# A change to a kernel

A Trainium2 kernel in Tile for eight cores. Each change is traced through the code before it is run; then its result is given, and at the end why.

## The inputs

From the reference program:

~~~python
D_MODEL = 1024
BATCH = 1
SEQ = 1024
DEPTH = 1
SB_HEADS = 8
SB_HEAD_DIM = 64
SB_WIDTH = SB_HEADS * SB_HEAD_DIM
Q_BLOCK = 128
DN_HEADS = 4
DN_HEAD_DIM = 128
DN_WIDTH = DN_HEADS * DN_HEAD_DIM
CONV_K = 4
CHUNK = 64
N_EXPERTS = 16
N_GROUPS = 4
EXPERTS_PER_GROUP = N_EXPERTS // N_GROUPS
TOP_K = 2
D_EXPERT = 512
ROUTE_BLOCK = 128
DEEPNORM_ALPHA = (2 * DEPTH) ** 0.25
DEEPNORM_BETA = (8 * DEPTH) ** -0.25
LN_EPS = 1e-5
NORM_EPS = 1e-6
PROJ_SPLITS = (SB_WIDTH, SB_WIDTH, SB_WIDTH, DN_WIDTH, DN_WIDTH, DN_WIDTH, DN_WIDTH, DN_HEADS, DN_HEADS, D_MODEL, D_MODEL)
VALUE_COLS = (2, 5)
PROJ_WIDTH = sum(PROJ_SPLITS)
kernel_name = "stickbreak_gdn_gated_hybrid_moe"
_drawn_inputs = setup_float32
def setup_float32(seed: int = 0) -> dict:
    key = jax.random.key(0)
    ks = jax.random.split(key, 20)
    f32 = jnp.float32
    L, D, E, F = DEPTH, D_MODEL, N_EXPERTS, D_EXPERT
    nrm = lambda k, shape: jax.random.normal(k, shape, f32)
    x = nrm(ks[0], (BATCH, SEQ, D))
    col_scale = jnp.concatenate([jnp.full((wd,), DEEPNORM_BETA if i in VALUE_COLS else 1.0, f32) for i, wd in enumerate(PROJ_SPLITS)])
    w_in = nrm(ks[1], (L, D, PROJ_WIDTH)) * (D ** -0.5) * col_scale
    conv_w = nrm(ks[2], (L, CONV_K, 3 * DN_WIDTH)) * (CONV_K ** -0.5)
    a_log = jnp.log(jax.random.uniform(ks[3], (L, DN_HEADS), f32, 1.0, 16.0))
    dt = jnp.exp(jax.random.uniform(ks[4], (L, DN_HEADS), f32, math.log(1e-3), math.log(1e-1)))
    dt_bias = dt + jnp.log(-jnp.expm1(-dt))
    onorm_g = 1.0 + 0.02 * nrm(ks[5], (L, DN_HEAD_DIM))
    w_br_a = nrm(ks[6], (L, SB_WIDTH, D)) * (SB_WIDTH ** -0.5) * DEEPNORM_BETA
    w_br_b = nrm(ks[7], (L, DN_WIDTH, D)) * (DN_WIDTH ** -0.5) * DEEPNORM_BETA
    w_o = nrm(ks[8], (L, D, D)) * (D ** -0.5) * DEEPNORM_BETA
    ln1_g = 1.0 + 0.02 * nrm(ks[9], (L, D))
    ln1_b = 0.01 * nrm(ks[10], (L, D))
    w_router = nrm(ks[11], (D, E)) * (D ** -0.5)
    router_bias = 0.01 * nrm(ks[12], (E,))
    w_gate = nrm(ks[13], (L, E, D, F)) * (D ** -0.5) * DEEPNORM_BETA
    w_up = nrm(ks[14], (L, E, D, F)) * (D ** -0.5) * DEEPNORM_BETA
    w_down = nrm(ks[15], (L, E, F, D)) * (F ** -0.5) * DEEPNORM_BETA
    ln2_g = 1.0 + 0.02 * nrm(ks[16], (L, D))
    ln2_b = 0.01 * nrm(ks[17], (L, D))
    return {"x": x, "w_in": w_in, "conv_w": conv_w, "a_log": a_log, "dt_bias": dt_bias, "onorm_g": onorm_g, "w_br_a": w_br_a, "w_br_b": w_br_b, "w_o": w_o, "ln1_g": ln1_g, "ln1_b": ln1_b, "w_router": w_router, "router_bias": router_bias, "w_gate": w_gate, "w_up": w_up, "w_down": w_down, "ln2_g": ln2_g, "ln2_b": ln2_b}
def setup_float32(seed=0):
    import zlib
    import numpy as np
    out = dict(_drawn_inputs(seed))
    spreads = {}
    factors = {'onorm_g': 28.582, 'ln1_b': 4.713, 'router_bias': 3.047, 'ln2_g': 8.167, 'ln2_b': 16.442}
    for name, (base, spread) in spreads.items():
        noise = np.random.default_rng([zlib.crc32(name.encode()), seed]).standard_normal(out[name].shape)
        drawn = base * np.exp(spread * noise) if base else spread * noise
        out[name] = __import__('jax').numpy.asarray(drawn.astype(out[name].dtype))
    for name, factor in factors.items():
        out[name] = (out[name] * factor).astype(out[name].dtype)
    return out
def setup_inputs():
    return {k: jnp.asarray(v).astype(jnp.bfloat16) for k, v in setup_float32(0).items()}
~~~

## The kernel

This version passes the check below. Parts that the changes do not touch are left out, as marked.

~~~python
import numpy as np
import ml_dtypes
import concourse.bass as bass
from concourse import mybir
from concourse.libnrt import PhysicalAddress, fabric_of
from concourse.kernels.custom_comms.mesh import tile_mesh_allgather_device, tile_mesh_alltoall_device
G8 = [list(range(8))]
BF = mybir.dt.bfloat16
F32 = mybir.dt.float32
ACT = mybir.ActivationFunctionType
OP = mybir.AluOpType
AX = mybir.AxisListType
ALPHA = 2.0 ** 0.25
ALPHA_HI = float(np.float32(ALPHA).astype(ml_dtypes.bfloat16))
ALPHA_LO = ALPHA - ALPHA_HI
PHYS = {PhysicalAddress.from_phys(i).to_logical(): i for i in range(128)}
LN_EPS = 1e-5
NORM_EPS = 1e-6
SL = 16
NDYN = 16 * SL
LIM = NDYN
BIG = 1e30
def input_shard_spec():
    return {}
def _consts():
    i = np.arange(128)
    r, c = i[:, None], i[None, :]
    mats = [np.eye(128)]
    for b in (1, 2, 4, 8, 16, 32, 64):
# ... lines 30 to 52 left out
def kernel(tc, ins, outs):
    nc = tc.nc
    V, S, PE, PO, SP = nc.vector, nc.scalar, nc.tensor, nc.gpsimd, nc.sync
# ... lines 56 to 65 left out
    def chip_core(arm, q):
        return PhysicalAddress.from_phys(PHYS[arm.logical - arm.logical % 8 + q])
    def engines_between(a_, b_):
        return fab.reachable_engines(a_.rid, a_.se_id, b_.rid, b_.se_id)
    def point_to_point(dst, sends, arrivals):
        with tc.collective(replica_groups=G8, shared_outs=[dst], sems=1, alternate_barrier_sems=True) as cc:
            for arm in tc.SwitchCoreId([mybir.EngineType.Pool], n=128):
                r = arm.logical % 8
                me = chip_core(arm, r)
                out_ = sends(r)
                if not out_:
                    cc.wait_entry_barrier(synchronizes=[dst])
                for q, d_, s_ in out_:
                    to = chip_core(arm, q)
                    cc.remote_dma(d_, s_, remote_sem=cc.sems[0], pid=to.pnc, routing_id=to.rid, dma_engine_mask=engines_between(me, to))
                frm = arrivals(r)
                if frm:
                    cc.wait_inc(cc.sems[0], sum(bin(engines_between(chip_core(arm, q), me)).count("1") for q in frm), acquire=[dst], expected_ns=1200)
    def bc(ap, shape, axis):
        return ap.unsqueeze(axis).to_broadcast(shape)
    cst = tc.alloc_tile_pool(name="cst", bufs=1)
    wp = tc.alloc_tile_pool(name="wp", bufs=1)
    ps = tc.alloc_tile_pool(name="ps", bufs=1, space=bass.MemoryType.PSUM)
    p1 = tc.alloc_tile_pool(name="p1", bufs=1)
    cyc = {"mode": 0, "n": 0}
    def bank(kind):
        if kind == "res0":
            return {"tag": "pg", "bufs": 1}
        if kind == "res1":
            return {"tag": "ps", "bufs": 4}
        if cyc["mode"] == 0:
            return {"tag": kind, "bufs": {"ps": 4, "pa": 3, "pg": 1}[kind]}
        cyc["n"] += 1
        if cyc["n"] % 2:
            return {"tag": "ps", "bufs": 4}
        return {"tag": "pa", "bufs": 3}
    def psf(shape, kind="ps"):
        return ps.tile(shape, F32, name="psf", **bank(kind))
    def psb(shape, kind="ps"):
        return ps.tile(shape, BF, name="psb", **bank(kind))
    def psa(shape):
        return psf(shape, "pa")
    def psba(shape):
        return psb(shape, "pa")
    def psg(shape):
        return psf(shape, "pg")
    def keep_warm(n, src):
        pw_ = psf([128, 512])
        for _ in range(n):
            PE.matmul(pw_[:], src[:, 0:128], src, start=True, stop=True)
    wz = cst.tile([128, 512], BF, name="wz")
    V.memset(wz[:], 0.0)
    keep_warm(9, wz[:])
    cb = cst.tile([128, 14, 128], BF, name="cb")
    S.dma_start(out=cb[:, 0, :], in_=cb_d[:, 0:128])
    NCF = cf_np.shape[1]
    cf = cst.tile([128, NCF], F32, name="cf")
    S.dma_start(out=cf[:], in_=cf_d[:])
    uincl, bigup = cf[:, 0:128], cf[:, 128:256]
    iota16, btab = cf[:, 384:400], cf[:, 400:402]
    mhalf, jtab, ktab, thr = cf[:, 402:418], cf[:, 434:450], cf[:, 450:457], cf[:, 458:474]
    wba = p1.tile([128, 8, 8], BF, name="wba")
    S.dma_start(out=wba[:], in_=w_in[:, :, 3584:3592])
    al = cst.tile([128, 2, 4], BF, name="al")
# ... lines 130 to 133 left out
    SP_ = SP.dma_start
    spid = nc.scalar.partition_id()
    sb_ = spid % 2
    pid = nc.sync.partition_id()
    sg = pid // 2
    b = pid % 2
    x2 = p1.tile([128, 8, 1040], BF, name="x2")
    xh, xq = x2[:, :, 0:528], x2[:, :, 528:1040]
    xa = []
    for i in range(4):
        t = p1.tile([128, 1024], BF, name="xn", tag="xn", bufs=4)
        SP_(out=t[:], in_=x_in[bass.ds(b * 512 + 128 * i, 128), :])
        xa.append(t)
    hal = p1.tile([4, 1024], BF, name="hal")
    SP_(out=hal[:], in_=x_in[bass.ds(b * 508, 4), :])
    wd = [None] * 3
    cw = p1.tile([128, 3, 4], BF, name="cw")
    def load_wd(j):
        t = p1.tile([128, 8, 128], BF, name=f"wdn{j}")
        SP_(out=t[:], in_=w_in[:, :, bass.ds(sg * 128 + 1536 + 512 * j, 128)])
        wd[j] = t
        SP_(out=cw[:, j, :], in_=ins["conv_w"][0].rearrange("t c -> c t")[bass.ds(sg * 128 + 512 * j, 128), :])
    load_wd(1)
    wqk = p1.tile([128, 8, 2, 64], BF, name="wqk")
    wva = p1.tile([128, 8, 64], BF, name="wva")
    for j in range(2):
        SP_(out=wqk[:, :, j, :], in_=w_in[:, :, bass.ds(pid * 64 + 512 * j, 64)])
    SP_(out=cb[:, 1:14, :], in_=cb_d[:].rearrange("p (a b) -> p a b", b=128)[:, 1:14, :])
    SP_(out=wva[:], in_=w_in[:, :, bass.ds(pid * 64 + 1024, 64)])
    load_wd(2)
    for i in range(2):
        SP.dma_start_transpose(out=xq[:, :, 256 * i:256 + 256 * i], in_=x_in[bass.ds(b * -512 + 512 + 256 * i, 256), :])
    load_wd(0)
    xo = cst.tile([128, 1024], BF, name="xo")
    SP_(out=xo[:], in_=x_in[bass.ds(pid * 128, 128), :])
    og = cst.tile([128, 1], BF, name="og")
    SP_(out=og[:], in_=ins["onorm_g"][:, :].rearrange("o d -> d o"))
    wgs = []
    def load_gate(q):
        c0 = 3072 if q == 0 else 3592 + 512 * (q - 1)
        t = wp.tile([128, 8, 512], BF, name="wgt", tag="wg", bufs=3)
        SP_(out=t[:], in_=w_in[:, :, c0:c0 + 512])
        wgs.append(t)
    wbr, lnp = [None, None], []
    def load_br(j):
        t = wp.tile([128, 4, 1024], BF, name=f"wbr{j}")
        SP_(out=t[:], in_=ins[("w_br_a", "w_br_b")[j]][0].rearrange("(k p) c -> p k c", p=128))
        wbr[j] = t
# ... lines 182 to 185 left out
    wo = wp.tile([128, 8, 1024], BF, name="wo")
    for h in range(2):
        SP_(out=wo[:, 4 * h:4 * h + 4, :], in_=ins["w_o"][0].rearrange("(k p) c -> p k c", p=128)[:, 4 * h:4 * h + 4, :])
    for nm in ("ln1_g", "ln1_b", "ln2_g", "ln2_b"):
        t = cst.tile([128, 1024], BF, name=nm)
        SP_(out=t[:], in_=ins[nm][:, :].to_broadcast([128, 1024]))
        lnp.append(t)
    wr = cst.tile([128, 8, 16], BF, name="wr")
    SP_(out=wr[:], in_=ins["w_router"][:, :].rearrange("(k p) c -> p k c", p=128))
    rb = cst.tile([128, 16], BF, name="rb")
# ... lines 196 to 198 left out
    ones = cst.tile([128, 1], BF, name="ones")
    PO.memset(ones[:], 1.0)
    onef = cst.tile([128, 1], F32, name="onef")
    PO.memset(onef[:], 1.0)
    csum = cst.tile([128, 17], F32, name="csum")
    PO.memset(csum[:, 0:1], 0.0)
    jown = cst.tile([1, 2], F32, name="jown")
    V.tensor_copy(jown[:], jtab[0:1, :].rearrange("p (d r) -> p d r", r=8)[:, :, bass.ds(vpid, 1)].rearrange("p d o -> p (d o)"))
    zeros = cst.tile([128, 1], F32, name="zeros")
    PO.memset(zeros[:], 0.0)
    bm = cst.tile([128, 1], F32, name="bm")
    V.tensor_copy(bm[:], btab[:, bass.ds(vb, 1)])
    qa = p1.tile([64, 1024], BF, name="qa")
    ka = p1.tile([64, 1024], BF, name="ka")
    va = p1.tile([128, 8, 64], BF, name="va")
    oa_s = cst.tile([128, 8, 64], BF, name="oa_s")
    oa_r = cst.tile([128, 8, 64], BF, name="oa_r")
    srecv = cst.tile([128, 128], BF, name="srecv")
    ob_s = cst.tile([128, 4, 128], BF, name="ob_s")
    ob_r = cst.tile([128, 4, 128], BF, name="ob_r")
    sg_t = cst.tile([128, 16, 128], BF, name="sgt")
    sz = cst.tile([128, 4, 128], BF, name="sz")
    def xpose(src, dst, eng):
        pt = psb([128, 8, 128])
        for k in range(8):
            PE.transpose(pt[:, k, :], src[:, k * 128:(k + 1) * 128], ident)
        if eng is V:
            V.tensor_copy(dst, pt[:])
        else:
            S.copy(dst, pt[:])
# ... lines 229 to 231 left out
    def gdn():
# ... lines 233 to 235 left out
        for k in range(8):
            PE.transpose(ph[:, k, :], hal[0:4, k * 128:(k + 1) * 128], ident[0:4, 0:4])
        V.tensor_scalar(xh[:, :, 12:16], ph[:], bm[:], None, OP.mult)
        p_ba = psf([128, 4, 8])
        for t in range(4):
            for k in range(8):
                PE.matmul(p_ba[:, t, :], xh[:, k, 16 + 128 * t:144 + 128 * t], wba[:, k, :], start=(k == 0), stop=(k == 7))
        ba = p1.tile([128, 4, 8], F32, name="ba")
        V.tensor_copy(ba[:], p_ba[:])
        bsel = p1.tile([128, 4], F32, name="bsel")
        asel = p1.tile([128, 4], F32, name="asel")
        alg = p1.tile([128, 2], F32, name="alg")
# ... lines 248 to 250 left out
        g = p1.tile([128, 4], F32, name="g")
        S.activation(g[:], asel[:], ACT.Softplus, bias=alg[:, 1:2])
        ea = p1.tile([128, 1], F32, name="ea")
        S.activation(ea[:], alg[:, 0:1], ACT.Exp)
        eb = p1.tile([128, 4], F32, name="eb")
        S.activation(eb[:], bsel[:], ACT.Exp, scale=-1.0)
        V.tensor_scalar(g[:], g[:], ea[:], -1.0, OP.mult, OP.mult)
        gb = p1.tile([128, 4, 128], F32, name="gb", tag="f2k", bufs=2)
        V.tensor_copy(gb[:], bc(g[:], [128, 4, 128], 2))
        dg = p1.tile([128, 12, 128], BF, name="dg")
        def proj(j):
            ub = p1.tile([128, 516], BF, name="ub", tag="ub", bufs=2)
            for h in range(2):
                pu = psf([128, 258])
                for k in range(8):
                    PE.matmul(pu[:], wd[j][:, k, :], xh[:, k, 12 + 258 * h:270 + 258 * h], start=(k == 0), stop=(k == 7))
                if h == 0:
                    V.tensor_copy(ub[:, 0:258], pu[:])
                else:
                    S.copy(ub[:, 258:516], pu[:])
            return ub
        def conv(j, ub):
            pc = psf([128, 512])
            for q in range(4):
                PE.matmul(pc[:], dg[:, 4 * j + q, :], ub[:, 1 + q:513 + q], start=(q == 0), stop=(q == 3))
            th = p1.tile([128, 512], BF, name="th", tag="th", bufs=2)
            S.activation(th[:], pc[:], ACT.Tanh, scale=0.5)
            c = p1.tile([128, 512], BF, name=f"cv{j}")
            V.scalar_tensor_tensor(c[:], th[:], 1.0, pc[:], OP.add, OP.mult)
            return c
        def taps(j, eng):
            eng.tensor_tensor(dg[:, 4 * j:4 * j + 4, :], bc(ident, [128, 4, 128], 1), bc(cw[:, j, :], [128, 4, 128], 2), OP.mult)
# ... lines 283 to 287 left out
        gc = p1.tile([128, 4], F32, name="gc")
# ... lines 289 to 294 left out
        beta = p1.tile([128, 4], F32, name="beta")
        V.tensor_scalar(eb[:], eb[:], 1.0, None, OP.add)
        V.reciprocal(beta[:], eb[:])
        nbeta = p1.tile([128, 4], F32, name="nbeta")
        V.tensor_scalar(nbeta[:], beta[:], -1.0, None, OP.mult)
        hbeta = p1.tile([128, 4], F32, name="hbeta")
        V.tensor_scalar(hbeta[:], beta[:], 0.5, None, OP.mult)
        tm = p1.tile([128, 4, 128], F32, name="tm", tag="f2k", bufs=2)
        V.tensor_tensor(tm[:], p_G[:], bc(bigup, [128, 4, 128], 1), OP.add)
        gl = p1.tile([128, 4], F32, name="gl")
        V.tensor_copy(gl[:], p_G[:, :, 127])
        gam = p1.tile([128, 4, 128], BF, name="gam")
        for t in range(4):
            S.activation(gam[:, t, :], tm[:, t, :], ACT.Exp, bias=gc[:, t:t + 1], scale=-1.0)
        ebc = p1.tile([128, 4, 128], BF, name="ebc")
        S.activation(ebc[:], p_G[:], ACT.Exp)
        gmb = p1.tile([128, 4, 128], BF, name="gmb")
        PO.tensor_tensor(gmb[:], gam[:], bc(nbeta[:], [128, 4, 128], 2), OP.mult)
        sqk = p1.tile([128, 512], BF, name="sqk")
        V.tensor_tensor(sqk[:], kTr[:], kTr[:], OP.mult)
# ... lines 315 to 320 left out
        rk2 = p1.tile([128, 4], F32, name="rk2")
        sse = p1.tile([128, 4], F32, name="sse")
        V.tensor_scalar(sse[:], p_ss[:], 4 * NORM_EPS, None, OP.add)
        V.reciprocal(rk2[:], sse[:])
        rk = p1.tile([128, 4], F32, name="rk")
        PO.tensor_tensor(rk[:], sse[:], mhalf[:, 0:4], OP.pow)
        An = p1.tile([128, 4, 128], BF, name="An")
        for t in range(4):
            V.scalar_tensor_tensor(An[:, t, :], pkk[:, t, :], rk2[:, t:t + 1], gmb[:, t, :], OP.mult, OP.mult)
        yield
        egc = p1.tile([128, 4], F32, name="egc")
        S.activation(egc[:], gc[:], ACT.Exp)
        egl = p1.tile([128, 4], F32, name="egl")
        S.activation(egl[:], gl[:], ACT.Exp)
        edec = p1.tile([128, 4], F32, name="edec")
        V.tensor_tensor(edec[:], gl[:], gc[:], OP.subtract)
        S.activation(edec[:], edec[:], ACT.Exp)
        AM = []
        def masks(l):
            a = p1.tile([128, 4, 128], BF, name=f"AM{l}")
            eng = V if l < 3 else PO
            eng.tensor_tensor(a[:], An[:], bc(cb[:, 1 + l, :], [128, 4, 128], 1), OP.mult)
            AM.append(a)
        masks(0)
        NG = 2
        TG = 4 // NG
        D, E = [], []
        for gi in range(NG):
            sl = slice(gi * TG, gi * TG + TG)
            d = p1.tile([128, TG, 128], BF, name="D", tag=f"D{gi}", bufs=2)
            V.tensor_tensor(d[:], AM[0][:, sl, :], bc(ident, [128, TG, 128], 1), OP.add)
            pe_ = psb([128, TG, 128])
            for t in range(TG):
                PE.transpose(pe_[:, t, :], d[:, t, :], ident)
            e = p1.tile([128, TG, 128], BF, name="E", tag=f"E{gi}", bufs=2)
# ... lines 356 to 358 left out
        for l in range(1, 7):
            masks(l)
        yield
        late = {}
        X = p1.tile([128, 4, 256], BF, name="X")
        KQ = p1.tile([128, 4, 256], BF, name="KQ")
        qd = p1.tile([128, 4, 128], BF, name="qd")
        epq = p1.tile([128, 4], F32, name="epq")
        def prep_k():
            skb = p1.tile([128, 4], F32, name="skb")
            V.tensor_tensor(skb[:], rk2[:], egc[:], OP.mult)
            V.tensor_tensor(skb[:], skb[:], beta[:], OP.mult)
            kp = psb([128, 4, 128])
            for t in range(4):
                PE.transpose(kp[:, t, :], kTr[:, 128 * t:128 * t + 128], ident)
            V.tensor_tensor(X[:, :, 128:256], kp[:], bc(skb[:], [128, 4, 128], 2), OP.mult)
            V.tensor_tensor(KQ[:, :, 0:128], kp[:], bc(edec[:], [128, 4, 128], 2), OP.mult)
        def prep_v():
            vT = conv(2, late["v"])
            sv = p1.tile([128, 4], F32, name="sv")
            PO.tensor_tensor(sv[:], rk[:], hbeta[:], OP.mult)
            vp = psb([128, 4, 128])
            for t in range(4):
                PE.transpose(vp[:, t, :], vT[:, 128 * t:128 * t + 128], ident)
            V.tensor_tensor(X[:, :, 0:128], vp[:], bc(sv[:], [128, 4, 128], 2), OP.mult)
        def prep_q():
            qT = late["qT"] = conv(0, late["q"])
            gT = psb([128, 4, 128])
            for t in range(4):
                PE.transpose(gT[:, t, :], gam[:, t, :], ident)
            gTs = p1.tile([128, 4, 128], BF, name="gTs")
            S.copy(gTs[:], gT[:])
            pkq = psf([128, 4, 128])
            for t in range(4):
                PE.matmul(pkq[:, t, :], kTr[:, 128 * t:128 * t + 128], qT[:, 128 * t:128 * t + 128], start=True, stop=True)
            V.tensor_tensor(KQ[:, :, 128:256], pkq[:], gTs[:], OP.mult)
            PO.tensor_tensor(qd[:], qT[:].rearrange("p (t c) -> p t c", t=4), ebc[:], OP.mult)
        def prep_rq():
            qT = late["qT"]
            sqq = p1.tile([128, 512], BF, name="sqq")
            V.tensor_tensor(sqq[:], qT[:], qT[:], OP.mult)
            p_sq = psf([128, 4])
            for t in range(4):
                PE.matmul(p_sq[:, t:t + 1], sqq[:, 128 * t:128 * t + 128], ones[:], start=True, stop=True)
            V.tensor_scalar(epq[:], p_sq[:], 128.0 * NORM_EPS, 512.0 * NORM_EPS * NORM_EPS, OP.mult, OP.add)
        def proj_v():
            taps(2, PO)
            late["v"] = proj(2)
        def proj_q():
            taps(0, PO)
            late["q"] = proj(0)
        preps = {1: (proj_v,), 2: (prep_v, prep_k), 3: (proj_q,), 4: (prep_q,), 5: (prep_rq,)}
        for l in range(1, 7):
            zs = []
            for gi in range(NG):
# ... lines 414 to 416 left out
                z = p1.tile([128, TG, 128], BF, name="Z", tag=f"Z{gi}", bufs=2)
# ... lines 418 to 420 left out
            for gi in range(NG):
# ... lines 422 to 429 left out
                e = p1.tile([128, TG, 128], BF, name="E", tag=f"E{gi}", bufs=2)
                S.copy(e[:], ped[:, 0])
                if l < 6:
                    d = p1.tile([128, TG, 128], BF, name="D", tag=f"D{gi}", bufs=2)
                    V.tensor_tensor(d[:], ped[:, 1], D[gi][:], OP.add)
                    D[gi] = d
                E[gi] = e
# ... lines 437 to 440 left out
        UW = p1.tile([128, 4, 256], BF, name="UW")
        MT = p1.tile([128, 4, 128], BF, name="MT")
        Qe = p1.tile([128, 4, 128], BF, name="Qe")
# ... lines 444 to 455 left out
        for gi in range(NG):
# ... lines 457 to 463 left out
            pms.append(pm)
        st = None
        SL_ = []
        for t in range(4):
            pS = psf([128, 128])
            if st is not None:
                PE.matmul(pS[:], MT[:, t, :], st, start=True, stop=False)
            PE.matmul(pS[:], KQ[:, t, 0:128], UW[:, t, 0:128], start=(st is None), stop=True)
            s_ = p1.tile([128, 128], BF, name="Sst", tag="Sst0", bufs=4)
            V.tensor_copy(s_[:], pS[:])
# ... lines 474 to 483 left out
        Mn = p1.tile([128, 3, 128], BF, name="Mn")
# ... lines 485 to 491 left out
        ol = p1.tile([128, 4, 128], F32, name="ol", tag="f2k", bufs=2)
        V.tensor_copy(ol[:], p_o[:])
        yield
        W = p1.tile([128, 4, 128], BF, name="W")
# ... lines 496 to 504 left out
        oss = p1.tile([128, 4], F32, name="oss")
        orn = p1.tile([128, 4], F32, name="orn")
        osum = p1.tile([128, 4, 128], F32, name="osum", tag="f2k", bufs=2)
        for t in (0, 2):
            V.tensor_tensor(osum[:, t:t + 2, :], pc[:, t:t + 2, :], ol[:, t:t + 2, :], OP.add)
        junk = p1.tile([128, 2, 128], BF, name="junk")
        for t in range(4):
            if t < 2:
                S.activation(junk[:, t, :], osum[:, t, :], ACT.Square, accum_out=oss[:, t:t + 1])
            else:
                V.scalar_tensor_tensor(ol[:, t, :], osum[:, t, :], 1.0, osum[:, t, :], OP.mult, OP.mult, accum_out=oss[:, t:t + 1])
        V.scalar_tensor_tensor(oss[:], oss[:], 1.0 / 128, epq[:], OP.mult, OP.add)
        PO.tensor_tensor(orn[:], oss[:], mhalf[:, 0:4], OP.pow)
        for t in range(4):
            if t < 2:
                S.activation(ob_s[:, t, :], osum[:, t, :], ACT.Copy, scale=orn[:, t:t + 1])
            else:
                V.tensor_scalar(ob_s[:, t, :], osum[:, t, :], orn[:, t:t + 1], None, OP.mult)
        yield
    def att_proj():
# ... lines 525 to 537 left out
    def pieces(n):
        r = []
        hi = n
        while hi > 0:
            lo = max(0, hi - 512)
            r.append((lo, hi))
            hi = lo
        return r
    def att():
        keeps, As, ATs = {}, {}, {}
        def stA(i):
            n = 128 * (i + 1)
            kp_ = p1.tile([128, 1024], F32, name="keep", tag="keep", bufs=2)
            keeps[i] = kp_
            for lo, hi in pieces(n):
                pz = psa([128, 512])
                PE.matmul(pz[:, 0:hi - lo], qa[:, 128 * i:128 * i + 128], ka[:, lo:hi], start=True, stop=True)
                S.activation(kp_[:, lo:hi], pz[:, 0:hi - lo], ACT.Sigmoid, scale=-0.125)
                if hi == n:
                    PO.affine_select(out=kp_[:, n - 128:n], in_=kp_[:, n - 128:n], pattern=[[-1, 128]], compare_op=OP.is_gt, fill=1.0, base=0, channel_multiplier=1)
                yield
        def stB(i):
            n = 128 * (i + 1)
            P = p1.tile([128, 1025], F32, name="P", tag="P", bufs=2)
            a = p1.tile([128, 1024], BF, name="a", tag="a", bufs=2)
            As[i] = a
            PO.memset(P[:, n:n + 1], 1.0)
            for lo, hi in pieces(n):
                V.tensor_tensor_scan(P[:, lo:hi][:, ::-1], keeps[i][:, lo:hi][:, ::-1], zeros[:].to_broadcast([128, hi - lo]), 1.0 if hi == n else P[:, hi:hi + 1], OP.mult, OP.add)
                PO.tensor_tensor(a[:, lo:hi], P[:, lo + 1:hi + 1], P[:, lo:hi], OP.subtract)
                yield
        def stC(i):
            pt = psba([128, 8, 128])
            for s in range(i, -1, -1):
                PE.transpose(pt[:, s, :], As[i][:, 128 * s:128 * s + 128], ident)
            aT = p1.tile([128, 8, 128], BF, name="aT", tag="aT", bufs=2)
            ATs[i] = aT
            S.copy(aT[:, 0:i + 1, :], pt[:, 0:i + 1, :])
            yield
        def stD(i):
            po = psa([128, 64])
            for s in range(i + 1):
                PE.matmul(po[:], ATs[i][:, s, :], va[:, s, :], start=(s == 0), stop=(s == i))
            S.copy(oa_s[:, i, :], po[:])
            yield
        order = list(range(7, -1, -1))
        for j in range(len(order) + 1):
            if j < len(order):
                yield from stA(order[j])
            if j > 0:
                yield from stC(order[j - 1])
            if j < len(order):
                yield from stB(order[j])
            if j > 0:
                yield from stD(order[j - 1])
    def gates():
        xoT = cst.tile([128, 8, 128], BF, name="xoT")
        V.tensor_copy(xoT[:], x2[:, :, bass.ds((vpid + vhalf) % 2 * 512 + vpid % 4 * 128 + 16, 128)])
        ogf = cst.tile([128, 1], F32, name="ogf")
        V.tensor_scalar(ogf[:], og[:], 0.5, None, OP.mult)
        yield
        for q in range(5):
            pg = psg([128, 4, 128]) if q < 4 else psa([128, 4, 128])
            for m in range(4):
                for k in range(8):
                    PE.matmul(pg[:, m, :], wgs[q][:, k, 128 * m:128 * m + 128], xoT[:, k, :], start=(k == 0), stop=(k == 7))
                    if k == 3 or (k == 7 and m < 3):
                        yield
            if q == 0:
                S.activation(sz[:], pg[:], ACT.Tanh, scale=0.5)
                V.scalar_tensor_tensor(sz[:], sz[:], 1.0, pg[:], OP.add, OP.mult)
                V.tensor_scalar(sz[:], sz[:], ogf[:], None, OP.mult)
            else:
                S.activation(sg_t[:, 4 * q - 4:4 * q, :], pg[:], ACT.Sigmoid)
            yield
    def step(gen, n=1):
        for _ in range(n):
            if next(gen, 1) == 1:
                return False
        return True
    G, AP_, AT, GA = gdn(), att_proj(), att(), gates()
    step(G, 2)
    step(AP_, 2)
    step(G, 1)
    step(G, 1)
    step(AP_, 2)
    live = True
    k = 0
    step(GA, 1)
    while live:
        with tc.high_priority():
            live = step(G)
        step(AT, 1 + (k % 3 != 2))
        k += 1
    point_to_point(ob_r[:], lambda r: [(r % 2 * 4 + t, ob_r[:, r // 2, :], ob_s[:, t, :]) for t in range(4)], lambda r: [2 * h + r // 4 for h in range(4)])
    while step(AT):
        pass
    tile_mesh_alltoall_device(tc, oa_r[:], oa_s[:], replica_groups=G8, stream="a")
    while step(GA):
        pass
    warm = cst.tile([128, 1], F32, name="warm")
    S.activation(warm[:], sg_t[:, 15, 127:128], ACT.Exp)
    p1.release()
    cyc["mode"] = 1
    p2 = tc.alloc_tile_pool(name="p2", bufs=1, reuse_waits="tile")
    wge, wue, wde = [], [], []
    for e in range(2):
        gu = p2.tile([128, 2, 8, 512], BF, name=f"wgu{e}")
        a_, b_ = gu[:, 0], gu[:, 1]
        c_ = p2.tile([128, 4, 1024], BF, name=f"wde{e}")
        for w_ in (a_, b_, c_):
            PO.tensor_copy(w_[0:1, 0, 0:1], ob_r[0:1, 0, 0:1])
        SP.dma_start(out=a_[:], in_=ins["w_gate"][0][bass.ds(pid * 2 + e, 1), :, :].rearrange("o (k p) c -> p (o k) c", p=128))
        SP.dma_start(out=b_[:], in_=ins["w_up"][0][bass.ds(pid * 2 + e, 1), :, :].rearrange("o (k p) c -> p (o k) c", p=128))
        SP.dma_start(out=c_[:], in_=ins["w_down"][0][bass.ds(pid * 2 + e, 1), :, :].rearrange("o (k p) c -> p (o k) c", p=128))
        wge.append(a_)
        wue.append(b_)
        wde.append(c_)
    def residual(src, dst, start):
        for h in range(2):
            PE.matmul(dst[h][:], cb[:, 9, :], src[:, 512 * h:512 * h + 512], start=start, stop=False)
            PE.matmul(dst[h][:], cb[:, 10, :], src[:, 512 * h:512 * h + 512], start=False, stop=False)
    def res_banks():
        return [psf([128, 512], "res0"), psf([128, 512], "res1")]
    m1 = p2.tile([128, 8, 128], BF, name="m1")
    m2 = p2.tile([128, 8, 128], BF, name="m2")
    oaT = p2.tile([128, 4, 128], BF, name="oaT")
    obT = p2.tile([128, 4, 128], BF, name="obT")
    def branch_a(h):
        pa = psf([128, 4, 128])
        for m in range(4):
            for k in range(4):
                PE.matmul(pa[:, m, :], wbr[0][:, k, 512 * h + 128 * m:512 * h + 128 * m + 128], oaT[:, k, :], start=(k == 0), stop=(k == 3))
        V.tensor_tensor(m1[:, 4 * h:4 * h + 4, :], pa[:], sg_t[:, 4 * h:4 * h + 4, :], OP.mult)
    def branch_b(q):
        pb = psf([128, 2, 128])
        for m in range(2):
            c0 = 256 * q + 128 * m
            for k in range(4):
                PE.matmul(pb[:, m, :], wbr[1][:, k, c0:c0 + 128], obT[:, k, :], start=(k == 0), stop=(k == 3))
        m2q = m2[:, 2 * q:2 * q + 2, :]
        V.tensor_tensor(m2q, pb[:], sg_t[:, 8 + 2 * q:10 + 2 * q, :], OP.mult)
        V.tensor_tensor(m2q, m2q, m1[:, 2 * q:2 * q + 2, :], OP.add)
    def wo_part(ks, hs=(0, 1)):
        for h in hs:
            for k in ks:
                PE.matmul(pmx[h][:], m2[:, k, :], wo[:, k, 512 * h:512 * h + 512], start=False, stop=(k == 7))
    with tc.manual_schedule(engines={mybir.EngineType.PE, V.engine}):
        pt = psb([128, 4, 128])
        for k in range(4):
            PE.transpose(pt[:, k, :], oa_r[:, 2 * k:2 * k + 2, :].rearrange("p a b -> p (a b)"), ident)
        V.tensor_copy(oaT[:], pt[:])
        pmx = res_banks()
        residual(xo, pmx, True)
        branch_a(0)
        pt = psb([128, 4, 128])
        for k in range(4):
            PE.transpose(pt[:, k, :], ob_r[:, k, :], ident)
        V.tensor_tensor(obT[:], pt[:], sz[:], OP.mult)
        branch_a(1)
        branch_b(0)
        branch_b(1)
        branch_b(2)
        wo_part((0, 1))
        branch_b(3)
        wo_part((2, 3, 4, 5))
        wo_part((6, 7), (0,))
        wo_part((6, 7), (1,))
        keep_warm(14, m2[:, 0:4, :].rearrange("p a b -> p (a b)"))
    def layer_norm(psums, gt, bt, out):
        st = p2.tile([128, 2, 6], F32, name="st", tag="st", bufs=1)
        for h in range(2):
            V.bn_stats(st[:, h, :], psums[h][:])
        mv = p2.tile([128, 2], F32, name="mv", tag="mv", bufs=1)
        V.bn_aggr(mv[:], st[:].rearrange("p a b -> p (a b)"))
        rs = p2.tile([128, 2], F32, name="rs", tag="rs", bufs=1)
        V.tensor_scalar(rs[:, 0:1], mv[:, 1:2], LN_EPS, None, OP.add)
        PO.tensor_tensor(rs[:, 0:1], rs[:, 0:1], mhalf[:, 0:1], OP.pow)
        V.tensor_scalar(rs[:, 1:2], mv[:, 0:1], -1.0, None, OP.mult)
        t_ = p2.tile([128, 1024], BF, name="lnt", tag="lnt", bufs=1)
        h0, h1 = slice(0, 512), slice(512, 1024)
        S.activation(t_[:, h1], psums[1][:], ACT.Identity, bias=rs[:, 1:2])
        V.scalar_tensor_tensor(t_[:, h0], psums[0][:], mv[:, 0:1], gt[:, h0], OP.subtract, OP.mult)
        V.tensor_tensor(t_[:, h1], t_[:, h1], gt[:, h1], OP.mult)
        V.tensor_scalar(t_[:, h0], t_[:, h0], rs[:, 0:1], None, OP.mult)
        S.activation(t_[:, h1], t_[:, h1], ACT.Copy, scale=rs[:, 0:1])
        V.tensor_tensor(out[:, h0], t_[:, h0], bt[:, h0], OP.add)
        V.tensor_tensor(out[:, h1], t_[:, h1], bt[:, h1], OP.add)
    hh = p2.tile([128, 1024], BF, name="hh")
    layer_norm(pmx, lnp[0], lnp[1], hh)
    hT = p2.tile([128, 8, 128], BF, name="hT")
    for h in range(2):
        pt = psb([128, 4, 128])
        for k in range(4):
            PE.transpose(pt[:, k, :], hh[:, 512 * h + 128 * k:512 * h + 128 * k + 128], ident)
        S.copy(hT[:, 4 * h:4 * h + 4, :], pt[:])
    pl = psf([128, 16])
    for k in range(8):
        PE.matmul(pl[:], hT[:, k, :], wr[:, k, :], start=(k == 0), stop=(k == 7))
    keep_warm(14, hT[:, 4:8, :].rearrange("p a b -> p (a b)"))
    def sm(name, n=16, dt=F32):
        return p2.tile([128, n], dt, name=name)
    nmx, ex, pr, sel = sm("nmx", 1), sm("ex"), sm("pr"), sm("sel")
    V.tensor_reduce(nmx[:], pl[:], AX.X, OP.max, negate=True)
    se = sm("se", 1)
    S.activation(ex[:], pl[:], ACT.Exp, bias=nmx[:], accum_out=se[:])
    S.activation(warm[:], ex[:, 0:1], ACT.Silu)
    V.reciprocal(se[:], se[:])
    V.scalar_tensor_tensor(sel[:], ex[:], se[:], rb[:], OP.mult, OP.add)
    def ranks(v, ngrp, out):
        d = p2.tile([128, ngrp, 4, 4], F32, name="rkd", tag=f"rkd{ngrp}")
        vj = v.rearrange("p (g j) -> p g j", j=4).unsqueeze(2).to_broadcast([128, ngrp, 4, 4])
        vi = v.rearrange("p (g i) -> p g i", i=4).unsqueeze(3).to_broadcast([128, ngrp, 4, 4])
        V.tensor_tensor(d[:], vj, vi, OP.subtract)
        V.tensor_tensor(d[:].rearrange("p g i j -> p g (i j)"), d[:].rearrange("p g i j -> p g (i j)"), thr.unsqueeze(1).to_broadcast([128, ngrp, 16]), OP.is_gt)
        V.tensor_reduce(out, d[:].rearrange("p g i j -> p (g i) j"), AX.X, OP.add)
    rk1, ins_, gsc, rk2, gsel = sm("rk1"), sm("ins_"), sm("gsc", 4), sm("rk2", 4), sm("gsel", 4)
    ranks(sel[:], 4, rk1[:])
    V.scalar_tensor_tensor(ins_[:], rk1[:], 2.0, sel[:], OP.is_lt, OP.mult)
    V.tensor_reduce(gsc[:], ins_[:].rearrange("p (g i) -> p g i", i=4), AX.X, OP.add)
    ranks(gsc[:], 1, rk2[:])
    V.tensor_scalar(gsel[:], rk2[:], 1.0, None, OP.is_lt)
    M = sm("M", 16, BF)
    V.scalar_tensor_tensor(M[:].rearrange("p (g i) -> p g i", i=4), rk1[:].rearrange("p (g i) -> p g i", i=4), 2.0, bc(gsel[:], [128, 4, 4], 2), OP.is_lt, OP.mult)
    pcn = psf([128, 16])
    PE.matmul(pcn[:], cb[:, 11, :], M[:], start=True, stop=True)
    pp = psf([128, 16])
    PE.matmul(pp[:], ustrict, M[:], start=True, stop=True)
    cnt_s = p2.tile([128, 16], BF, name="cnt_s")
    S.copy(cnt_s[:], pcn[:])
    cnt_r = p2.tile([128, 8, 16], BF, name="cnt_r")
    xrs = [p2.tile([128, 8, 8 * SL], BF, name=f"xr{i}") for i in range(4)]
    cd_block = tc.collective(replica_groups=G8, shared_outs=[cnt_r[:]] + [t[:] for t in xrs], sems=5, stream="d")
    cd = cd_block.__enter__()
    cd.remote_dma_broadcast_einops(cnt_r[:], cnt_s[:], remote_sem=cd.sems[4], repeat="R p f -> S p R f")
    cd.wait_inc(cd.sems[4], 16, acquire=[cnt_r[:]])
    pq_ = sm("pq_")
    V.scalar_tensor_tensor(pq_[:], pp[:], -1000.0, M[:], OP.add, OP.mult)
    PH = p2.tile([128, 2, 8, SL], BF, name="PH")
    shp = [128, 2, 8, SL]
    V.tensor_tensor(PH[:], iota16.unsqueeze(1).unsqueeze(1).to_broadcast(shp), pq_[:].rearrange("p (r e) -> p e r", e=2).unsqueeze(3).to_broadcast(shp), OP.is_equal)
    ovm, posp = sm("ovm"), sm("posp")
    V.scalar_tensor_tensor(ovm[:], pp[:], SL - 0.5, M[:], OP.is_gt, OP.mult)
    V.tensor_scalar(posp[:], pp[:], 1.0 - SL, None, OP.add)
    wt, sw = sm("wt"), sm("sw", 1)
    V.tensor_tensor(wt[:], ex[:], M[:], OP.mult)
    V.tensor_reduce(sw[:], wt[:], AX.X, OP.add)
    V.reciprocal(sw[:], sw[:])
    V.tensor_scalar(wt[:], wt[:], sw[:], None, OP.mult)
    xd, yr, hids, cnt = {}, {}, {}, [0]
    def evac(out, in_):
        if cnt[0] % 2 == 0:
            V.tensor_copy(out, in_)
        else:
            S.copy(out, in_)
        cnt[0] += 1
    xss = {}
    def dispatch(pi, ph):
        xs = p2.tile([128, 8, 8, SL], BF, name=f"xs{pi}")
        for d0 in range(0, 8, 4):
            px = psf([128, 4, 8, SL])
            for d in range(4):
                PE.matmul(px[:, d].rearrange("p r s -> p (r s)"), hh[:, 128 * (d0 + d):128 * (d0 + d) + 128], ph, start=True, stop=True)
            evac(xs[:, :, d0:d0 + 4, :].rearrange("p r d s -> p d r s"), px[:])
        xss[pi] = xs
        xr = xrs[pi]
        inc = cd.remote_dma_broadcast_einops(xr[:], xs[:].rearrange("p r d s -> p r (d s)"), remote_sem=cd.sems[pi], rearrange="R P S F -> S P R F")
        cd.wait_inc(cd.sems[pi], inc, acquire=[xr[:]])
        xd[pi] = xr[:].rearrange("p r (d s) -> p d r s", d=8)
    def expert_in(pi, f0s=(0, 2)):
        if pi not in hids:
            hids[pi] = p2.tile([128, 4, 128], BF, name="hid", tag="hid", bufs=2)
        for f0 in f0s:
            pg = psf([128, 2, 128])
            pu = psf([128, 2, 128])
            for p_, w_ in ((pg, wge[pi]), (pu, wue[pi])):
                for f in range(2):
                    for d in range(8):
                        PE.matmul(p_[:, f, :], w_[:, d, 128 * (f0 + f):128 * (f0 + f) + 128], xd[pi][:, d], start=(d == 0), stop=(d == 7))
            sgt = p2.tile([128, 2, 128], BF, name="sgt_", tag="sgt_", bufs=2)
            S.activation(sgt[:], pg[:], ACT.Silu)
            V.tensor_tensor(hids[pi][:, f0:f0 + 2, :], pu[:], sgt[:], OP.mult)
    def expert_out(pi):
        ys = p2.tile([128, 1024], BF, name="ys", tag="ys", bufs=4)
        for h in range(2):
            py = psf([128, 512])
            for f in range(4):
                PE.matmul(py[:], hids[pi][:, f, :], wde[pi][:, f, 512 * h:512 * h + 512], start=(f == 0), stop=(f == 3))
            if h == 0:
                V.tensor_copy(ys[:, 0:512], py[:])
            else:
                S.copy(ys[:, 512:1024], py[:])
        y_ = yr[pi]
        inc = cr.remote_dma_broadcast_einops(y_[:], ys[:], remote_sem=cr.sems[pi], rearrange="R (S p) f -> S (R p) f", sizes={"p": SL})
        cr.wait_inc(cr.sems[pi], inc, acquire=[y_[:]])
    for e in range(2):
        dispatch(e, PH[:, e].rearrange("p r s -> p (r s)"))
    tmax, exn, Gm, top = sm("tmax"), sm("exn"), sm("Gm"), sm("top", 8)
    V.tensor_reduce(tmax[:], cnt_r[:].rearrange("p r e -> p e r"), AX.X, OP.max)
    ex7 = p2.tile([128, 16, 7], F32, name="ex7")
    V.tensor_tensor(ex7[:], bc(tmax[:], [128, 16, 7], 2), bc(ktab, [128, 16, 7], 1), OP.is_gt)
    V.tensor_reduce(exn[:], ex7[:], AX.X, OP.add)
    V.tensor_tensor_scan(csum[:, 1:17], onef[:].to_broadcast([128, 16]), exn[:], 0.0, OP.mult, OP.add)
    V.scalar_tensor_tensor(Gm[:], csum[:, 0:16], float(SL), posp[:], OP.mult, OP.add)
    V.tensor_tensor(Gm[:], Gm[:], ovm[:], OP.mult)
    V.max(top[:], Gm[:])
    slots = cb[:, 12:14, :].rearrange("p a b -> p (a b)")
    PX = p2.tile([128, NDYN], BF, name="PX")
    PXa = p2.tile([128, NDYN], BF, name="PXa")
    V.tensor_scalar(PXa[:], slots, top[:, 0:1], None, OP.is_equal)
    V.scalar_tensor_tensor(PX[:], slots, top[:, 1:2], PXa[:], OP.is_equal, OP.add)
    exo = p2.tile([1, 3], F32, name="exo")
    exi = p2.tile([1, 3], mybir.dt.int32, name="exi")
    exj = p2.tile([1, 16], F32, name="exj")
    for d in range(2):
        V.tensor_scalar(exj[:], csum[0:1, 1:17], jown[0:1, d:d + 1], 0.0, OP.is_le, OP.add, accum_out=exo[:, d:d + 1])
    V.tensor_scalar(exj[:], csum[0:1, 1:17], LIM / SL + 0.5, 0.0, OP.is_gt, OP.add, accum_out=exo[:, 2:3])
    V.tensor_scalar(exi[:, 0:2], exo[:, 0:2], 15.0, None, OP.min)
    V.tensor_copy(exi[:, 2:3], exo[:, 2:3])
    def load_dyn(pi, names):
        e_ = edyn[pi]
        for nm, lst, sh in (("w_gate", wge, [128, 8, 512]), ("w_up", wue, [128, 8, 512]), ("w_down", wde, [128, 4, 1024])):
            if nm in names:
                if pi == 2:
                    w_ = wp.tile(sh, BF, name=f"{nm}x{pi}", tag="wg", bufs=3)
                elif nm == "w_down":
                    w_ = wp.tile([128, 8, 1024], BF, name="wo")[:, 0:4, :]
                else:
                    w_ = wp.tile([128, 4, 1024], BF, name="wbr0" if nm == "w_gate" else "wbr1")[:].rearrange("p a (b c) -> p (a b) c", c=512)
                if pi == 3 or nm == "w_down":
                    V.tensor_copy(w_[0:1, 0, 0:1], xss[3][0:1, 0, 0, 0:1])
                SP.dma_start(out=w_[:], in_=ins[nm][0][bass.ds(e_, 1), :, :].rearrange("o (k p) c -> p (o k) c", p=128))
                lst.append(w_)
    edyn = {2 + d: SP.value_load(exi[0:1, d:d + 1], min_val=0, max_val=15) for d in range(2)}
    load_dyn(2, ("w_gate", "w_up"))
    expert_in(0, (0,))
    for d in range(2):
        dispatch(2 + d, PX[:, 128 * d:128 * d + 128])
    tc.no_sync_barrier()
    expert_in(0, (2,))
    cd_block.__exit__(None, None, None)
    for pi in range(4):
        yr[pi] = p2.tile([128, 1024], BF, name=f"yr{pi}")
    cr_block = tc.collective(replica_groups=G8, shared_outs=[yr[pi][:] for pi in range(4)], sems=4, stream="r")
    cr = cr_block.__enter__()
    load_dyn(2, ("w_down",))
    load_dyn(3, ("w_gate", "w_up", "w_down"))
    expert_in(1)
    PWT = []
    pw = p2.tile([128, 4, 128], BF, name="pw")
    V.tensor_tensor(pw[:, 0:2, :].rearrange("p e (r s) -> p e r s", s=SL), PH[:], wt[:].rearrange("p (r e) -> p e r", e=2).unsqueeze(3).to_broadcast(shp), OP.mult)
    wj = sm("wj", 2)
    wk_ = sm("wk_")
    for q in range(2):
        V.scalar_tensor_tensor(wk_[:], Gm[:], top[:, q:q + 1], wt[:], OP.is_equal, OP.mult, accum_out=wj[:, q:q + 1])
    pwx = pw[:, 2:4, :].rearrange("p d s -> p (d s)")
    V.tensor_scalar(PXa[:], slots, top[:, 0:1], wj[:, 0:1], OP.is_equal, OP.mult)
    V.tensor_scalar(pwx, slots, top[:, 1:2], wj[:, 1:2], OP.is_equal, OP.mult)
    V.tensor_tensor(pwx, pwx, PXa[:], OP.add)
    pt = psb([128, 4, 128])
    for t in range(4):
        PE.transpose(pt[:, t, :], pw[:, t, :], ident)
    pwt = p2.tile([128, 4, 128], BF, name="pwt")
    S.copy(pwt[:], pt[:])
    expert_out(0)
    expert_out(1)
    expert_in(2)
    expert_out(2)
    expert_in(3)
    expert_out(3)
    cr_block.__exit__(None, None, None)
    pf = res_banks()
    novr = nc.values_load(exi[0:1, 2:3], engines=[en.engine for en in (SP, PE, S, V)], min_val=0, max_val=16)
    def leftover(e):
        gu = p2.tile([128, 2, 8, 512], BF, name="wgu0")
        ws = [gu[:, 0], gu[:, 1], p2.tile([128, 4, 1024], BF, name="wde0")]
        for nm, w_ in zip(("w_gate", "w_up", "w_down"), ws):
            SP.dma_start(out=w_[:], in_=ins[nm][0][e].rearrange("(k p) c -> p k c", p=128))
        wcol = p2.tile([128, 1], F32, name="wcol", tag="wcol", bufs=1)
        V.scalar_tensor_tensor(wcol[:], Gm[:, e:e + 1], LIM + 0.5, wt[:, e:e + 1], OP.is_gt, OP.mult)
        hid = p2.tile([128, 4, 128], BF, name="hido", tag="hido", bufs=1)
        sgt = p2.tile([128, 4, 128], BF, name="sgto", tag="sgto", bufs=1)
        pg = ps.tile([128, 4, 128], F32, name="psf", tag="pa", bufs=3)
        pu = ps.tile([128, 4, 128], F32, name="psf", tag="pa", bufs=3)
        for w_, p_ in ((ws[0], pg), (ws[1], pu)):
            for f in range(4):
                for d in range(8):
                    PE.matmul(p_[:, f, :], w_[:, d, 128 * f:128 * f + 128], hT[:, d, :], start=(d == 0), stop=(d == 7))
        S.activation(sgt[:], pg[:], ACT.Silu)
        V.tensor_tensor(hid[:], pu[:], sgt[:], OP.mult)
        for h in range(2):
            py = ps.tile([128, 512], F32, name="psf", tag="pa", bufs=3)
            for f in range(4):
                PE.matmul(py[:], hid[:, f, :], ws[2][:, f, 512 * h:512 * h + 512], start=(f == 0), stop=(f == 3))
            yo = p2.tile([128, 512], BF, name="yo", tag="yo", bufs=2)
            V.tensor_scalar(yo[:], py[:], wcol[:], None, OP.mult)
            PE.matmul(pf[h][:], ident, yo[:], start=False, stop=False)
    for pi in range(4):
        if pi == 3:
            residual(hh, pf, False)
            tc.mark_branch_hint_location("ovf", "LikelyTaken", engines=[en.engine for en in (SP, PE, S, V)])
            with tc.If(novr > 0, preferred_fallthrough_block=True, label="ovf"):
                leftover(15)
                for e in range(14, -1, -1):
                    with tc.If(novr > 15 - e):
                        leftover(e)
        for h in range(2):
            PE.matmul(pf[h][:], pwt[:, pi, :], yr[pi][:, 512 * h:512 * h + 512], start=(pi == 0), stop=(pi == 3))
    ot = p2.tile([128, 1024], BF, name="ot")
    layer_norm(pf, lnp[2], lnp[3], ot)
    oall = p2.tile([128, 2, 8, 512], BF, name="wgu1")
    with tc.collective(replica_groups=G8, shared_outs=[oall[:]], sems=2) as cc:
        for arm in tc.SwitchCoreId([mybir.EngineType.Pool], n=128):
            r = arm.logical % 8
            p0 = chip_core(arm, 0)
            masks = {q: engines_between(chip_core(arm, q), p0) for q in range(1, 8)}
            if r:
                for h in range(2):
                    cc.remote_dma(oall[:, h, r, :], ot[:, 512 * h:512 * h + 512], remote_sem=cc.sems[h], pid=p0.pnc, routing_id=p0.rid, dma_engine_mask=masks[r])
            else:
                cc.wait_entry_barrier(synchronizes=[oall[:]])
                for h in range(2):
                    cc.wait_inc(cc.sems[h], sum(bin(m).count("1") for m in masks.values()), acquire=[oall[:, h]])
    ov = outs[0][0].rearrange("(r p) (h f) -> p h r f", p=128, h=2)
    with tc.If(pid == 0):
        for h in range(2):
            SP.dma_start(out=ov[:, h, 0, :], in_=ot[:, 512 * h:512 * h + 512])
        for h in range(2):
            SP.dma_start(out=ov[:, h, 1:8, :], in_=oall[:, h, 1:8, :])
    p2.release()
    ps.release()
    wp.release()
    cst.release()
~~~

## The check

Each version is built for the chip and then run in the instruction-level simulator with its race detector on. The run must end, and the outputs must be finite and agree with the reference within bounds. A version can fail by a data race, a semaphore race, a deadlock, NaN or inf, wrong values, a read of memory that it has not written, or a refusal by the build. The simulator fills memory that was never written with NaN and refuses most reads of bytes that still belong to an earlier tile. Tile gives a tile its slot at its first write; tiles of one tag take their slots in the order in which the code first writes them, while other ready work may be reordered; a deadlock over slots is found when the kernel is built. The race detector takes semaphore waits and drains, with what follows from them, as order. Queue order serves between TensorE's matmuls and transposes, except in the row-tile case below; on another engine it does not order a compute instruction's write after an earlier compute instruction's read, whatever the distance. It also counts as data races, when nothing orders them, two engines on one PSUM bank and 32-partition quadrant, reads included; two matmuls from different row tiles of one tiling mode into one bank and quadrant; and two Pool instructions in which different Q7 cores both read or both write the same 16 partitions, the cores being counted from each operand's start partition. A wait on an engine's compute instruction covers its earlier compute instructions. Most reads of SBUF or PSUM bytes last written under another tensor's name are refused, padding included.

## Change 1, to the kernel above

~~~diff
--- before.py
+++ after.py
@@ -711,8 +711,7 @@
         mv = p2.tile([128, 2], F32, name="mv", tag="mv", bufs=1)
         V.bn_aggr(mv[:], st[:].rearrange("p a b -> p (a b)"))
         rs = p2.tile([128, 2], F32, name="rs", tag="rs", bufs=1)
-        V.tensor_scalar(rs[:, 0:1], mv[:, 1:2], LN_EPS, None, OP.add)
-        PO.tensor_tensor(rs[:, 0:1], rs[:, 0:1], mhalf[:, 0:1], OP.pow)
+        PO.tensor_scalar(rs[:, 0:1], mv[:, 1:2], LN_EPS, -0.5, OP.add, OP.pow)
         V.tensor_scalar(rs[:, 1:2], mv[:, 0:1], -1.0, None, OP.mult)
         t_ = p2.tile([128, 1024], BF, name="lnt", tag="lnt", bufs=1)
         h0, h1 = slice(0, 512), slice(512, 1024)
~~~

### Trace

1. The diff has one hunk, inside `layer_norm`. It removes the Vector add `V.tensor_scalar(rs[:, 0:1], mv[:, 1:2], LN_EPS, None, OP.add)` and the Pool power `PO.tensor_tensor(rs[:, 0:1], rs[:, 0:1], mhalf[:, 0:1], OP.pow)`. It adds one Pool instruction, `PO.tensor_scalar(rs[:, 0:1], mv[:, 1:2], LN_EPS, -0.5, OP.add, OP.pow)`. It touches `rs` (`[128, 2]` F32, tag `rs`, bufs 1), `mv` (`[128, 2]` F32, tag `mv`, bufs 1) and a dropped read of `mhalf`. No PSUM bank and no explicit semaphore changes.

2. Values. The old pair computes `(mv[:, 1:2] + 1e-5)` into `rs[:, 0:1]`, then raises that to the entry of `mhalf`. The filling of `mhalf` is in `_consts`, which is left out, but its name and its use in `orn` and `rk` as an inverse root fit -0.5. The new form applies op0 with scalar 1e-5, then op1 with scalar -0.5. The same two-operation order appears in the printed `V.tensor_scalar(g[:], g[:], ea[:], -1.0, OP.mult, OP.mult)`. The base is a variance plus 1e-5, so it is positive and the power gives no NaN. The intermediate was F32 before, so no rounding to bf16 is lost or gained.

3. Does Pool read PSUM now? `V.bn_stats(st[:, h, :], psums[h][:])` is the PSUM reader and it stays on Vector. `mv` comes from `p2.tile`, and `p2` is allocated without a PSUM space. The Trainium skill's PSUM page forbids GpSimd any PSUM operand; both operands here are in SBUF, so that rule is met.

4. Who writes `mv[:, 1:2]` first? `V.bn_aggr(mv[:], ...)` writes both columns before the new line. The edge was Vector to Vector and is now Vector to Pool. Tile traces this read after write and emits the wait, since the hunk lies outside any critical section. The `manual_schedule` block for PE and Vector has already closed before the first call at `layer_norm(pmx, ...)`.

5. Does `rs` still get a slot properly? Its first write in program order is now Pool's, and the second is `V.tensor_scalar(rs[:, 1:2], mv[:, 0:1], -1.0, None, OP.mult)`. The two write bytes 0 to 3 and 4 to 7 of each partition row, so neither order damages the other. Later readers are `bias=rs[:, 1:2]` on ScalarE, `rs[:, 0:1]` on Vector and `scale=rs[:, 0:1]` on ScalarE. Each has a traced producer; the Pool result already crossed to those engines before.

6. Second trip, `layer_norm(pf, lnp[2], lnp[3], ot)`. The new `mv` waits for the old tile's readers, which now include Pool's instruction. The new `rs` waits for the first call's `t_` scalings. All of those precede the routing and experts, and none depends on the second call. With bufs 1 there is no cycle: `mv` is not held by anything that needs the next `mv`.

7. Are two Pool instructions in conflict over partitions? The neighbour on Pool before the first call is a `PO.tensor_copy` touching weights at partition 0, or earlier gdn work; the new operands all start at partition 0 and cover 128. Core k therefore reads and writes its own 16 partitions. The removed Pool instruction had the same start partitions, and the self-dependence through `rs` (Vector write, Pool in-place) is gone.

8. Removed wait: Pool on Vector's add. Pool now waits on `bn_aggr` instead. Vector's shared-port lock may cost time, with no effect on values. `mhalf` is still read by `orn` and `rk`.

9. Is the instruction legal? Shapes are `[128, 1]` in and out, both F32, start addresses multiples of 4, and the scalars are immediates. Pool runs `OP.pow` in printed lines only as `tensor_tensor`. Pool as a `tensor_scalar` engine with add followed by power is not printed anywhere, and the Trainium skill does not say whether this form is accepted. The detour through a tile of exponents leaves some doubt, because an immediate would have been shorter. No printed line shows a refusal, so this stays an open risk and not a finding.

10. Weighing. No race, stale read, slot cycle or change of value follows from the code. The riskiest new access is Pool's read of `mv[:, 1:2]`, closed by `V.bn_aggr(mv[:], ...)` and the traced edge. The remaining way to fail is a build refusal of power in Pool's `tensor_scalar`, which no line establishes. The forecast is that the version passes, with H as the only serious alternative.

Verdict before the run: it passes the check (chance of passing: 60 in 100).

### Result

The version was refused by the build.

~~~text
AssertionError: tensor_scalar on nc.gpsimd: op0=add and op1=pow must each be one of bypass, add, subtract, mult, max, min, is_equal, is_gt, is_ge, is_le, is_lt, the Pool engine's TENSOR_SCALAR op set (neuron-cc: NCC_IXCG966 "Instruction engine check failed (Pool)"; a bit-vector op pair is a Vector-engine-only form there, NCC_IBIR766). not_equal and the bit-vector ops run on nc.vector.tensor_scalar; divide, pow, mod and abs_max on neither engine's tensor_scalar
~~~

## Trying a fix

The message refuses `tensor_scalar` on `nc.gpsimd` because its `op1=pow` is outside Pool's set for that form; `op0=add` is in the set. The only printed line with that pair is the one that the change added, `PO.tensor_scalar(rs[:, 0:1], mv[:, 1:2], LN_EPS, -0.5, OP.add, OP.pow)`. The message also gives `pow` to neither engine's `tensor_scalar`, so moving the line to Vector would not help. One repair is to keep the inverse root on Pool, straight from `mv`, with a form that takes `pow`. The passing kernel already uses `PO.tensor_tensor` with `mhalf` and `OP.pow`. Splitting the line into a Pool add and that Pool power keeps the Vector add out of the chain. The printed powers for `rk` and `orn` already use `tensor_tensor` and need no mending.

~~~diff
--- before.py
+++ after.py
@@ -712,5 +712,6 @@
         V.bn_aggr(mv[:], st[:].rearrange("p a b -> p (a b)"))
         rs = p2.tile([128, 2], F32, name="rs", tag="rs", bufs=1)
-        PO.tensor_scalar(rs[:, 0:1], mv[:, 1:2], LN_EPS, -0.5, OP.add, OP.pow)
+        PO.tensor_scalar(rs[:, 0:1], mv[:, 1:2], LN_EPS, None, OP.add)
+        PO.tensor_tensor(rs[:, 0:1], rs[:, 0:1], mhalf[:, 0:1], OP.pow)
         V.tensor_scalar(rs[:, 1:2], mv[:, 0:1], -1.0, None, OP.mult)
         t_ = p2.tile([128, 1024], BF, name="lnt", tag="lnt", bufs=1)
~~~

Pool's `tensor_scalar` now carries only `add`, which the message lists, and the power is the instruction of the passing kernel. Both Pool instructions start at partition 0, so each Q7 core reads what it wrote itself, and the dependence through `rs` is tracked. The values equal the old pair's. The remaining risk is a refusal of a Pool `tensor_scalar` without a second operation, or a difference in ordering now that the add runs on Pool; both look small. Chance of passing: 92 in 100.

The patched version passed the check.

The run confirms that Pool's `tensor_scalar` builds with `add` and no second operation, and that the version passes; it was not run on a chip. The patch cures the fault for the check: the refused form is gone. It keeps the part of the change that takes the Vector add out of the chain. It gives up the fusion into one instruction and the dropped read of `mhalf`. The printed code shows no other place to mend.

## Why change 1 failed

Each instruction form has its own set of operations on each engine, and the builder checks both operations of a `tensor_scalar` against that set. The message gives the sets of `tensor_scalar`, and the passing kernel's Pool `tensor_tensor` with `OP.pow` shows that another form's set can differ. The message names only the engine, the form and the operations, and no operand, shape or memory. Before the change these lines were protected because Vector's `tensor_scalar` carried only the add, and the power went through Pool's `tensor_tensor` with its exponent in a tile.

On a chip. The build refuses this version, so no program exists and nothing reaches a chip.

The trace in hindsight. Step 9 asked the right question and drew the wrong conclusion. It observed that Pool runs `OP.pow` in printed lines "only as `tensor_tensor`", then left the matter as "an open risk and not a finding". Step 10 accordingly forecast a pass.

That forecast needs an operation legal in one instruction form to be legal in another on the same engine. Step 9 gave too little weight to the detour through a tile of exponents. `PO.tensor_tensor(rk[:], sse[:], mhalf[:, 0:4], OP.pow)`, the same form for `orn`, and the removed `rs` line all spend a constant tile on an exponent that an immediate could hold. The removed pair is the strongest sign: `mv` and `rs` are both in SBUF, so nothing about memory forced the add and the power apart. The passing kernel prints no `tensor_scalar` with `pow` on any engine.

Step 2's match with `V.tensor_scalar(g[:], ...)` shows only that a `tensor_scalar` can carry two operations, on Vector and with `mult` twice. Step 3, on memory, and step 4, on the edge from `bn_aggr`, hold, and the patched version relies on both, but neither bears on which operations a form accepts.

To carry over. When a change moves an operation into another instruction form, check that the engine's form takes that operation: here Pool's `tensor_scalar` refuses `pow`, which Pool's `tensor_tensor` accepts. Constant tiles kept only to feed an exponent are a sign that the immediate form is not available.
